# A change to a kernel

A Trainium2 kernel in Tile. Each change is traced through the code before it is run; then its result is given, and at the end why.

## The inputs

From the reference program:

~~~python
D_MODEL = 1024
BATCH = 1
SEQ = 512
DEPTH = 1
N_MEM = 256
RMS_EPS = 1e-6
GN_EPS = 1e-5
ATT_HEADS = 8
ATT_HEAD_DIM = 64
ATT_WIDTH = ATT_HEADS * ATT_HEAD_DIM
ROT_DIM = ATT_HEAD_DIM // 4
ROPE_THETA = 500000.0
DILATED_PATTERNS = ((128, 1), (512, 4), (2048, 16))
RET_HEADS = 4
RET_HEAD_DIM = 128
RET_WIDTH = RET_HEADS * RET_HEAD_DIM
RET_CHUNK = 128
RET_ROPE_THETA = 10000.0
MIX_WIDTH = ATT_WIDTH + RET_WIDTH
IN_PROJ_WIDTH = 3 * ATT_WIDTH + 4 * RET_WIDTH
XATT_HEADS = 4
XATT_HEAD_DIM = D_MODEL // XATT_HEADS
FFN_HIDDEN = -(-(8 * D_MODEL) // (3 * 256)) * 256
kernel_name = "hymba_dilated_retention_hybrid_layer"
_drawn_inputs = setup_inputs
def setup_inputs(seed: int = 0) -> dict:
    key = jax.random.key(seed)
    ks = jax.random.split(key, 20)
    def w(k, shape, fan_in):
        return jax.random.normal(k, shape, jnp.float32) * (fan_in ** -0.5)
    def gain(k, n):
        return 1.0 + 0.05 * jax.random.normal(k, (DEPTH, n), jnp.float32)
    return {
        "x": jax.random.normal(ks[0], (BATCH, SEQ, D_MODEL), jnp.float32),
        "mem": jax.random.normal(ks[1], (BATCH, N_MEM, D_MODEL), jnp.float32),
        "pre_mix_g": gain(ks[2], D_MODEL),
        "post_mix_g": gain(ks[3], D_MODEL),
        "w_in": w(ks[4], (DEPTH, D_MODEL, IN_PROJ_WIDTH), D_MODEL),
        "attn_gn_g": gain(ks[5], ATT_WIDTH),
        "ret_gn_g": gain(ks[6], RET_WIDTH),
        "w_out": w(ks[7], (DEPTH, MIX_WIDTH, D_MODEL), MIX_WIDTH),
        "pre_mem_g": gain(ks[8], D_MODEL),
        "post_mem_g": gain(ks[9], D_MODEL),
        "mem_norm_g": gain(ks[10], D_MODEL),
        "w_q_mem": w(ks[11], (DEPTH, D_MODEL, D_MODEL), D_MODEL),
        "w_kv_mem": w(ks[12], (DEPTH, D_MODEL, 2 * D_MODEL), D_MODEL),
        "w_o_mem": w(ks[13], (DEPTH, D_MODEL, D_MODEL), D_MODEL),
        "pre_ffn_g": gain(ks[14], D_MODEL),
        "post_ffn_g": gain(ks[15], D_MODEL),
        "w_gate_up": w(ks[16], (DEPTH, D_MODEL, 2 * FFN_HIDDEN), D_MODEL),
        "w_down": w(ks[17], (DEPTH, FFN_HIDDEN, D_MODEL), FFN_HIDDEN),
    }
def setup_inputs(seed=0):
    import zlib
    import numpy as np
    out = dict(_drawn_inputs(seed))
    spreads = {}
    factors = {'ret_gn_g': 2.731}
    for name, (base, spread) in spreads.items():
        noise = np.random.default_rng([zlib.crc32(name.encode()), seed]).standard_normal(out[name].shape)
        drawn = base * np.exp(spread * noise) if base else spread * noise
        out[name] = __import__('jax').numpy.asarray(drawn.astype(out[name].dtype))
    for name, factor in factors.items():
        out[name] = (out[name] * factor).astype(out[name].dtype)
    return out
~~~

## The kernel

This version passes the check below.

~~~python
import math
from contextlib import ExitStack
import numpy as np
import concourse.bass as bass
import concourse.tile as tile
from concourse import mybir
from concourse.masks import make_identity
from concourse._compat import with_exitstack
F32 = mybir.dt.float32
F32R = mybir.dt.float32r
BF16 = mybir.dt.bfloat16
I32 = mybir.dt.int32
AF = mybir.ActivationFunctionType
ALU = mybir.AluOpType
AX = mybir.AxisListType
P = 128
D = 1024
S = 512
NM = 256
KT = D // P
TB = S // P
AH, AD = 8, 64
RH, RD = 4, 128
ROT = 16
XH, XD = 4, 256
FF = 2816
FT = FF // P
EPS = 1e-6
GN_EPS = 1e-5
PATTERNS = ((128, 1), (512, 4), (2048, 16))
NEG = -1.0e30
@with_exitstack
def hybrid_layer(ctx, tc, t, out):
    nc = tc.nc
    cp = ctx.enter_context(tc.tile_pool(name="cp", bufs=1))
    up = ctx.enter_context(tc.tile_pool(name="up", bufs=21))
    rawp = ctx.enter_context(tc.tile_pool(name="rawp", bufs=2))
    wk = ctx.enter_context(tc.tile_pool(name="wk", bufs=4))
    sm = ctx.enter_context(tc.tile_pool(name="sm", bufs=4))
    psp = ctx.enter_context(tc.tile_pool(name="psp", bufs=8, space=bass.MemoryType.PSUM))
    cnt = [0]
    def uname(p):
        cnt[0] += 1
        return f"{p}{cnt[0]}"
    def bank(name):
        return psp.tile([P, 512], F32, tag="ps", name=uname(name))
    def unit(name, dt=F32):
        return up.tile([P, 2048], dt, tag="u", name=uname(name))
    def pair(name):
        return unit(name + "h", F32R), unit(name + "l", F32R)
    def work(name):
        return wk.tile([P, 512], F32, tag="w2k", name=uname(name))
    def row(name):
        return wk.tile([P, D], F32, tag="w4k", name=uname(name), bufs=2)
    def junk():
        return wk.tile([P, D], BF16, tag="junk", name=uname("junk"), bufs=1)
    def small(shape, name):
        big = math.prod(shape[1:]) > 8
        return sm.tile(shape, F32, tag="big" if big else "tiny", name=uname(name), bufs=2 if big else 32)
    def cut(pr, *idx):
        return pr[0][idx], pr[1][idx]
    def part(pr, c0, n):
        return pr[0][:, c0:c0 + n], pr[1][:, c0:c0 + n]
    def mm3(o, sta, mov, start, stop):
        (sh, sl), (mh, ml) = sta, mov
        nc.tensor.matmul(o, lhsT=sh, rhs=mh, start=start, stop=False)
        nc.tensor.matmul(o, lhsT=sh, rhs=ml, start=False, stop=False)
        nc.tensor.matmul(o, lhsT=sl, rhs=mh, start=False, stop=stop)
    def split(src, hi, lo, scale=None):
        if scale is None:
            nc.scalar.copy(hi, src)
            nc.vector.tensor_sub(lo, src, hi.bitcast(F32))
        else:
            nc.scalar.mul(hi, src, scale)
            nc.vector.scalar_tensor_tensor(lo, src, scale, hi.bitcast(F32), op0=ALU.mult, op1=ALU.subtract)
    chunks = [(name, i) for name, idx in (
        ("w_in", range(14)), ("w_kv", range(8)), ("w_out", (2, 3, 0, 1)), ("w_q", range(4)), ("w_o", range(4)),
        ("w_gu", range(FT)), ("w_dn", range(FT // 2))) for i in idx]
    loaded = {}
    def load(pieces=1, swap=False):
        key = chunks.pop(0)
        src = t[key[0]][key[1]]
        raw = rawp.tile([P, 2048], F32, tag="raw", name=uname("raw"))
        w = pair("w")
        n = 2048 // pieces
        for i in range(pieces):
            c = slice(i * n, (i + 1) * n)
            nc.sync.dma_start(raw[:, c], src[:, c])
        n = 2048 // max(2, pieces)
        for i in range(max(2, pieces)):
            c = slice(i * n, (i + 1) * n)
            if swap and i == 0:
                nc.vector.tensor_copy(w[0][:, c], raw[:, c])
                nc.vector.tensor_sub(w[1][:, c], raw[:, c], w[0][:, c].bitcast(F32))
            else:
                split(raw[:, c], w[0][:, c], w[1][:, c])
        loaded[key] = w
    def take(name, i, ahead=2):
        while (name, i) not in loaded:
            load()
        while chunks and len(loaded) - 1 < ahead:
            load()
        return loaded.pop((name, i))
    def ahead(name, i):
        while (name, i) in chunks:
            load()
    def rsqrt(v, n, name, e=None):
        e = e or nc.vector
        y = small([P, n], name + "y")
        w = small([P, n], name + "w")
        if n == 1:
            nv = small([P, 1], name + "n")
            e.tensor_scalar(y.bitcast(I32), v.bitcast(I32), -0.5, 1597463007.0, op0=ALU.mult, op1=ALU.add)
            e.tensor_scalar_mul(nv, v, -0.5)
            for _ in range(3):
                e.tensor_scalar(w, y, y, nv, op0=ALU.mult, op1=ALU.mult)
                e.tensor_scalar(y, w, 1.5, y, op0=ALU.add, op1=ALU.mult)
            return y
        nc.vector.tensor_scalar(y.bitcast(I32), v.bitcast(I32), -0.5, 1597463007.0, op0=ALU.mult, op1=ALU.add)
        for _ in range(3):
            nc.vector.tensor_mul(w, y, y)
            nc.vector.scalar_tensor_tensor(w, w, -0.5, v, op0=ALU.mult, op1=ALU.mult)
            nc.vector.scalar_tensor_tensor(y, w, 1.5, y, op0=ALU.add, op1=ALU.mult)
        return y
    def row_rstd(rows, n, width, name, eps=EPS, e=None):
        ss = small([P, n], name + "s")
        for i, r in enumerate(rows):
            nc.scalar.activation(junk()[:, :width], r, AF.Square, accum_out=ss[:, i:i + 1])
        v = small([P, n], name + "v")
        (e or nc.vector).tensor_scalar(v, ss, 1.0 / width, eps, op0=ALU.mult, op1=ALU.add)
        return rsqrt(v, n, name, e)
    def load_rows(name):
        x = [unit("x") for _ in range(2)]
        for i in range(2):
            nc.sync.dma_start(x[i].rearrange("p (b d) -> p b d", b=2),
                              t["x"][i * 256:(i + 1) * 256, :].rearrange("(b p) d -> p b d", p=P))
        return [x[b // 2][:, (b % 2) * D:(b % 2 + 1) * D] for b in range(TB)]
    def load_gain(name):
        g = wk.tile([P, D], F32, tag="g", name=uname("g"), bufs=2)
        src = t[name]
        nc.sync.dma_start(g, bass.AP(tensor=src.tensor, offset=src.offset, ap=[[0, P], [1, D]]))
        return g
    def bcast_row(col, n, dst):
        ps = bank("bc")
        for b in range(n):
            dg = wk.tile([P, P], F32, tag="diag", name=uname("diag"), bufs=1)
            nc.vector.tensor_scalar_mul(dg, ident, col[:, b:b + 1])
            nc.tensor.matmul(ps[:, b * P:(b + 1) * P], lhsT=ones, rhs=dg, start=True, stop=True)
        nc.vector.tensor_copy(dst, ps[:, :n * P])
    gT = cp.tile([P, 3, KT], F32, name="gT")
    nc.scalar.dma_start(gT, t["gT"])
    hT = [pair("hT") for _ in range(2)]
    def hx(k, c0, n):
        return part(hT[k // 4], (k % 4) * S + c0, n)
    def load_xT(k, between=None):
        raw = work("xraw")
        nc.sync.dma_start(raw, t["xT"][:, k, :])
        if between:
            between()
        split(raw, *hx(k, 0, S), gT[:, 0, k:k + 1])
    ident = cp.tile([P, P], F32, name="ident")
    ones = cp.tile([P, P], F32, name="ones")
    nc.gpsimd.memset(ones, 1.0)
    make_identity(nc, ident)
    nc.scalar.mul(junk()[:, :1], ones[:, :1], ones[:, :1])
    load_xT(0, lambda: load(4, True))
    load_xT(1)
    load_xT(2)
    load_xT(3)
    load(2)
    for k in range(4, KT):
        load_xT(k)
    load()
    x = load_rows("x")
    load()
    w_rqk = [take("w_in", i, 0) for i in range(4)]
    rope = unit("rope").rearrange("p (c s) -> p c s", c=4)
    nc.sync.dma_start(rope, t["rope"])
    warm = bank("warm")
    for _ in range(10):
        nc.tensor.matmul(warm[:, :P], lhsT=ones, rhs=ones, start=True, stop=True)
    rqT, rkT = unit("rqT"), unit("rkT")
    pss = [bank("rqk") for _ in range(8)]
    def rqk(f, k):
        w = w_rqk[k // 2]
        mm3(pss[f], part(w, (k % 2) * D + f * P, P), hx(k, 0, S), k == 0, k == KT - 1)
    for k in range(4):
        for f in range(8):
            rqk(f, k)
    ahead("w_in", 4)
    rstd0 = row_rstd(x, TB, D, "r0")
    rbc = None
    for f in range(8):
        for k in range(4, KT):
            rqk(f, k)
        ps = pss[f]
        if rbc is None:
            sc = work("sc")
            nc.scalar.copy(sc, ps)
            ps = sc
            pss[0] = None
            rbc = work("rbc")
            bcast_row(rstd0, TB, rbc)
            for i in range(4):
                nc.gpsimd.tensor_mul(rope[:, i, :], rope[:, i, :], rbc)
        dst = (rqT if f % 2 == 0 else rkT)[:, (f // 2) * S:(f // 2 + 1) * S]
        t1, t2 = work("t1"), work("t2")
        nc.vector.tensor_mul(t1, ps, rope[:, 0, :])
        nc.vector.tensor_mul(t2[0:64], ps[64:128], rope[64:128, 1, :])
        nc.vector.tensor_mul(t2[64:128], ps[0:64], rope[0:64, 1, :])
        nc.gpsimd.tensor_add(dst, t1, t2)
    w_rqk.clear()
    def tok_proj(c0, name, evict):
        ws = []
        def one(b):
            if b == 0:
                ws[:] = [take("w_in", c0, 1), take("w_in", c0 + 1, 2)]
            ps = bank(name)
            for k in range(KT):
                mm3(ps, hx(k, b * P, P), part(ws[k // 4], (k % 4) * 512, 512), k == 0, k == KT - 1)
            if b == TB - 1:
                ws.clear()
            evict(b, ps)
        return [lambda b=b: one(b) for b in range(TB)]
    rv, rg = unit("rv"), unit("rg")
    def evict_rv(b, ps):
        nc.scalar.mul(rv[:, b * 512:(b + 1) * 512], ps, rstd0[:, b:b + 1])
    def evict_rg(b, ps):
        nc.scalar.activation(rg[:, b * 512:(b + 1) * 512], ps, AF.Silu, scale=rstd0[:, b:b + 1])
    for f in tok_proj(4, "rv", evict_rv):
        f()
    rtab = unit("rtab")
    nc.sync.dma_start(rtab[:, :2 * 512], t["rtab"])
    decay, xi = (rtab[:, i * 512:(i + 1) * 512].rearrange("p (h s) -> p h s", h=RH) for i in range(2))
    zeta = cp.tile([P, RH], F32, name="zeta")
    nc.sync.dma_start(zeta, t["zeta"])
    lmask = cp.tile([P, S], F32, name="lmask")
    nc.sync.dma_start(lmask, t["lmask"])
    rgs = tok_proj(6, "rg", evict_rg)
    for f in rgs[:2]:
        f()
    yT = {}
    def yx(k, c0, n):
        return part(yT[k // 4], (k % 4) * S + c0, n)
    def y_transposed(src, k):
        if k // 4 not in yT:
            yT[k // 4] = pair("yT")
        ps = bank("yt")
        for b in range(TB):
            c = b * 512 + (k % 4) * P
            nc.tensor.transpose(ps[:, b * P:(b + 1) * P], src[:, c:c + P], ident)
        split(ps, *yx(k, 0, S), gT[:, 2, k:k + 1])
    off = [0, 512, 1024, 896]
    inn, key, state = {}, {}, {}
    def ret_inner(h):
        u = unit("ret")
        inn[h] = u
        ps, kt = bank("inn"), bank("kt")
        for c in range(TB):
            s0 = slice(h * S + c * P, h * S + (c + 1) * P)
            nc.tensor.matmul(ps[:, c * P:(c + 1) * P], lhsT=rkT[:, s0], rhs=rqT[:, s0], start=True, stop=True)
        for c in range(TB - 1):
            nc.tensor.transpose(kt[:, c * P:(c + 1) * P], rkT[:, h * S + c * P:h * S + (c + 1) * P], ident)
        nc.vector.tensor_mul(u[:, :512].rearrange("p (c s) -> p c s", c=TB), ps.rearrange("p (c s) -> p c s", c=TB),
                             decay[:, h, None, :].to_broadcast([P, TB, P]))
        nc.scalar.mul(u[:, 512:896], kt[:, :384], zeta[:, h:h + 1])
        nc.gpsimd.tensor_mul(u[:, 896:1280].rearrange("p (c s) -> p c s", c=TB - 1),
                             rqT[:, h * S + P:(h + 1) * S].rearrange("p (c s) -> p c s", c=TB - 1),
                             xi[:, h, None, :].to_broadcast([P, TB - 1, P]))
    def ret_state(h):
        u = inn[h]
        ps = bank("rs")
        for c in range(TB - 1):
            nc.tensor.matmul(ps[:, c * P:(c + 1) * P], lhsT=u[:, 512 + c * P:512 + (c + 1) * P],
                             rhs=rv[:, c * 512 + h * RD:c * 512 + (h + 1) * RD], start=True, stop=True)
        r = u[:, 1280:1664]
        nc.scalar.copy(r[:, :P], ps[:, :P])
        gamma = math.exp(P * math.log(1.0 - 2.0 ** (-5.0 - h)))
        for c in range(1, TB - 1):
            nc.vector.scalar_tensor_tensor(r[:, c * P:(c + 1) * P], r[:, (c - 1) * P:c * P], gamma,
                                           ps[:, c * P:(c + 1) * P], op0=ALU.mult, op1=ALU.add)
    def ret_outer(h):
        ro = bank("ro")
        u = inn.pop(h)
        st = small([P, TB, 6], "rst")
        mv = small([P, TB, 2], "rmv")
        for b in range(TB):
            o = ro[:, b * P:(b + 1) * P]
            nc.tensor.matmul(o, lhsT=u[:, b * P:(b + 1) * P], rhs=rv[:, b * 512 + h * RD:b * 512 + (h + 1) * RD],
                             start=True, stop=b == 0)
            if b:
                nc.tensor.matmul(o, lhsT=u[:, 896 + (b - 1) * P:896 + b * P], rhs=u[:, 1280 + (b - 1) * P:1280 + b * P],
                                 start=False, stop=True)
        for b in range(TB):
            nc.vector.bn_stats(st[:, b, :], ro[:, b * P:(b + 1) * P])
        for b in range(TB):
            nc.vector.bn_aggr(mv[:, b, :], st[:, b, :])
        v = small([P, TB], "rvv")
        nc.vector.tensor_scalar(v, mv[:, :, 1], GN_EPS, None, op0=ALU.add)
        rs = rsqrt(v, TB, "rr")
        z = work("rz")
        nb = small([P, TB], "rnb")
        nc.gpsimd.tensor_mul(nb, mv[:, :, 0], rs)
        nc.gpsimd.tensor_scalar_mul(nb, nb, -1.0)
        for b in range(TB):
            nc.scalar.activation(z[:, b * P:(b + 1) * P], ro[:, b * P:(b + 1) * P], AF.Identity,
                                 bias=nb[:, b:b + 1], scale=rs[:, b:b + 1])
        rgh = rg.rearrange("p (b h d) -> p b h d", b=TB, h=RH)[:, :, h, :]
        nc.gpsimd.tensor_mul(rgh, z.rearrange("p (b d) -> p b d", b=TB), rgh)
    def ret_out(h):
        y_transposed(rg, 4 + h)
    qk = [unit("qk", F32R) for _ in range(4)]
    kl = unit("kl", F32R)
    av = unit("av")
    ha, hb = slice(0, 64), slice(64, 128)
    def split_q(f, v):
        for i, (h, g) in enumerate(((ha, hb), (hb, ha))):
            o = qk[f][:, i * S:(i + 1) * S]
            nc.scalar.copy(o[h], v[h])
            nc.vector.tensor_sub(o[g], v[h], o[h].bitcast(F32))
    def split_k(f, v):
        for i, (h, g) in enumerate(((ha, hb), (hb, ha))):
            o = qk[f][:, (2 + i) * S:(3 + i) * S]
            nc.scalar.copy(o[h], v[h])
            nc.vector.tensor_sub(kl[h, f * S:(f + 1) * S], v[h], o[h].bitcast(F32))
            nc.scalar.copy(o[g], o[h].bitcast(F32))
    hr = ROT // 2
    swap = [*range(hr, ROT), *range(hr), *range(ROT, 32)]
    late = []
    def flush():
        while late:
            fn, f, v = late.pop()
            fn(f, v)
    def head_proj(c0, store, name):
        ws = {}
        def one(f):
            if f % 2 == 0:
                ws[0] = take("w_in", c0 + f // 2)
            w = ws[0]
            ps = bank(name)
            for k in range(KT):
                mm3(ps, part(w, k * 256 + (f % 2) * P, P), hx(k, 0, S), k == 0, k == KT - 1)
            t1, t2 = work("t1"), work("t2")
            nc.vector.tensor_mul(t1, ps, rope[:, 2, :])
            nc.vector.stream_shuffle(t2, ps, swap)
            e = nc.vector if f == 3 else nc.gpsimd
            e.tensor_mul(t2, t2, rope[:, 3, :])
            e.tensor_add(t1, t1, t2)
            flush()
            late.append((store, f, t1))
        return [lambda f=f: one(f) for f in range(4)]
    def evict_av(b, ps):
        nc.scalar.mul(av[:, b * 512:(b + 1) * 512], ps, rstd0[:, b:b + 1])
    scale = AD ** -0.5
    poff = [512 + 384, 1024, 512, 0]
    sbank = [(2, 0), (2, 256), (1, 0), (0, 0)]
    pts, pTs, oTb, lsum = {}, {}, {}, {}
    ya = unit("ya")
    def att_scores(h):
        pr, hh = h // 2, h % 2
        rows = slice(hh * 64, hh * 64 + 64)
        if hh == 0:
            lsum[pr] = small([P, TB, 2], "al")
        l = lsum[pr]
        pt = unit("p")
        mx = small([P, TB], "amx")
        nm = small([P, TB], "anm")
        bk = [bank("s") for _ in range(3)]
        for qb in (3, 2, 0, 1):
            n = (qb + 1) * P
            nn = max(n, 256)
            c = qk[pr][:, hh * S + qb * P:hh * S + (qb + 1) * P]
            ps = bk[sbank[qb][0]][:, sbank[qb][1]:sbank[qb][1] + nn]
            nc.tensor.matmul(ps, lhsT=c, rhs=qk[pr][:, (2 + hh) * S:(2 + hh) * S + nn], start=True, stop=False)
            nc.tensor.matmul(ps, lhsT=c[rows], rhs=kl[rows, pr * S:pr * S + nn], start=False, stop=True)
        for qb in (3, 2, 0, 1):
            n = (qb + 1) * P
            ps = bk[sbank[qb][0]][:, sbank[qb][1]:sbank[qb][1] + n]
            nc.vector.tensor_tensor_reduce(pt[:, poff[qb]:poff[qb] + n], ps, lmask[:, S - n:S], scale,
                                           -3.0e38, ALU.add, ALU.max, mx[:, qb:qb + 1])
        nc.vector.tensor_scalar_mul(nm, mx, -1.0)
        for qb in (3, 2, 0, 1):
            c = slice(poff[qb], poff[qb] + (qb + 1) * P)
            nc.scalar.activation(pt[:, c], pt[:, c], AF.Exp, bias=nm[:, qb:qb + 1], scale=1.0,
                                 accum_out=l[:, qb, hh:hh + 1])
        pts[h] = pt
    def att_transposes(h):
        pt = pts.pop(h)
        u = unit("pT")
        bk = [bank("ptr") for _ in range(3)]
        for kb in (0, 1, 3, 2):
            ps = bk[off[kb] // 512]
            for qb in range(kb, TB):
                o = off[kb] % 512 + (qb - kb) * P
                nc.tensor.transpose(ps[:, o:o + P], pt[:, poff[qb] + kb * P:poff[qb] + (kb + 1) * P], ident)
        nc.scalar.copy(u[:, 0:512], bk[0])
        nc.vector.tensor_copy(u[:, 512:1024], bk[1])
        nc.scalar.copy(u[:, 1024:1280], bk[2][:, :256])
        pTs[h] = u
    def att_values(h):
        pr, hh = h // 2, h % 2
        rows = slice(hh * 64, hh * 64 + 64)
        if hh == 0:
            oTb[pr] = bank("oT")
        u = pTs.pop(h)
        for kb in range(TB):
            nc.tensor.matmul(oTb[pr][rows, kb * P:S], lhsT=av[:, kb * 512 + h * AD:kb * 512 + (h + 1) * AD],
                             rhs=u[:, off[kb]:off[kb] + S - kb * P], start=kb == 0, stop=kb == TB - 1)
        if hh == 1:
            ot = work("ot")
            nc.scalar.copy(ot, oTb.pop(pr))
            oTb[pr] = ot
    def att_norm(pr):
        ot = oTb.pop(pr)
        l = lsum.pop(pr)
        ps = bank("otr")
        for b in range(TB):
            nc.tensor.transpose(ps[:, b * P:(b + 1) * P], ot[:, b * P:(b + 1) * P], ident)
        sq = work("sq")
        nc.scalar.activation(sq, ps, AF.Square)
        ss = small([P, TB, 2], "ass")
        nc.vector.tensor_reduce(ss, sq.rearrange("p (b h d) -> p b h d", b=TB, h=2), axis=AX.X, op=ALU.add)
        l2 = small([P, TB, 2], "al2")
        nc.vector.tensor_mul(l2, l, l)
        nc.vector.tensor_scalar_mul(l2, l2, EPS)
        v = small([P, TB * 2], "avv")
        nc.vector.scalar_tensor_tensor(v.rearrange("p (b h) -> p b h", b=TB), ss, 1.0 / AD, l2,
                                       op0=ALU.mult, op1=ALU.add)
        rs = rsqrt(v, TB * 2, "ar").rearrange("p (b h) -> p b h", b=TB)
        y = ya.rearrange("p (b q h d) -> p b q h d", b=TB, q=4, h=2)[:, :, pr]
        nc.vector.tensor_tensor(y,
                                ps.rearrange("p (b h d) -> p b h d", b=TB, h=2),
                                rs[:, :, :, None].to_broadcast([P, TB, 2, AD]), op=ALU.mult)
    def att_out(pr):
        y_transposed(ya, pr)
    mem = {}
    def mem_prepare():
        raw = rawp.tile([P, KT, NM], F32, tag="raw", name=uname("memTr"))
        nc.sync.dma_start(raw, t["memT"])
        m = pair("memT")
        for k in range(KT):
            split(raw[:, k, :], *part(m, k * NM, NM), gT[:, 1, k:k + 1])
        mem["T"] = m
        mem["k"], mem["v"] = pair("kT"), pair("vm")
    def mem_stats():
        mrow = rawp.tile([P, 2, D], F32, tag="raw", name=uname("mrow"))
        nc.sync.dma_start(mrow, t["mem"].rearrange("(b p) d -> p b d", p=P))
        mem["r"] = row_rstd([mrow[:, b, :] for b in range(2)], 2, D, "rm")
        mem["bc"] = cp.tile([P, NM], F32, name="mbc")
        bcast_row(mem["r"], 2, mem["bc"])
    def mem_keys(f):
        if f % 2 == 0:
            mem["w"] = take("w_kv", f // 2, 1)
        ps = bank("mk")
        for k in range(KT):
            mm3(ps[:, :NM], part(mem["w"], k * 256 + (f % 2) * P, P), part(mem["T"], k * NM, NM), k == 0, k == KT - 1)
        kf = work("kf")
        nc.vector.tensor_mul(kf[:, :NM], ps[:, :NM], mem["bc"])
        hi, lo = part(mem["k"], f * NM, NM)
        nc.scalar.copy(hi, kf[:, :NM])
        nc.gpsimd.tensor_sub(lo, kf[:, :NM], hi.bitcast(F32))
    def mem_values(c, b):
        if b == 0:
            mem["w"] = [take("w_kv", 4 + 2 * c + i, i) for i in range(2)]
        ps = bank("mv")
        for k in range(KT):
            mm3(ps, part(mem["T"], k * NM + b * P, P), part(mem["w"][k // 4], (k % 4) * 512, 512), k == 0, k == KT - 1)
        vf = work("vf")
        nc.scalar.mul(vf, ps, mem["r"][:, b:b + 1])
        hi, lo = part(mem["v"], b * D + c * 512, 512)
        nc.scalar.copy(hi, vf)
        nc.gpsimd.tensor_sub(lo, vf, hi.bitcast(F32))
    aq = head_proj(8, split_q, "aq")
    ak = head_proj(10, split_k, "ak")
    ret_inner(0)
    rgs[2]()
    ret_inner(1)
    ret_state(0)
    rgs[3]()
    mem_stats()
    rest = aq + ak
    for step in ((ret_outer, 0), None, (ret_state, 1), (ret_inner, 2), None, (ret_outer, 1), (ret_state, 2), None,
                 (ret_inner, 3), (ret_outer, 2), None, (ret_state, 3), None, (ret_outer, 3)):
        if step:
            step[0](step[1])
        else:
            rest.pop(0)()
    avs = tok_proj(12, "av", evict_av)
    for f in rest:
        f()
    avs[0]()
    flush()
    avs[1]()
    att_scores(0)
    avs[2]()
    att_scores(1)
    avs[3]()
    mem_prepare()
    fill = [lambda f=f: mem_keys(f) for f in range(8)] + [lambda c=c, b=b: mem_values(c, b) for c in range(2) for b in range(2)]
    def filler(n=1):
        for _ in range(n):
            if fill:
                fill.pop(0)()
    for i in range(AH):
        if i != 1:
            att_transposes(i)
        if i:
            filler()
        if i % 2 == 0 and i >= 2:
            att_norm(i // 2 - 1)
        if i + 2 < AH:
            att_scores(i + 2)
        if i == 0:
            att_transposes(1)
        if i % 3 == 2:
            filler()
        att_values(i)
    x = load_rows("x")
    g1 = load_gain("post_mix_g")
    ret_out(0)
    att_norm(3)
    ret_out(1)
    filler()
    ret_out(2)
    ret_out(3)
    for p in range(3):
        att_out(p)
    ahead("w_out", 2)
    filler(9)
    att_out(3)
    w_out = {c: take("w_out", c, 0) for c in (2, 3, 0, 1)}
    def residual(pss, b, g, e=None, cuts=((0, 512), (512, 512))):
        e = e or nc.vector
        ss = small([P, len(cuts)], "ps")
        z = row("z")
        v = small([P, 1], "pv")
        for i, (c0, n) in enumerate(cuts):
            c = slice(c0, c0 + n)
            ps = pss[c0 // 512][:, c0 % 512:c0 % 512 + n]
            nc.scalar.activation(junk()[:, :n], ps, AF.Square, accum_out=ss[:, i:i + 1])
            e.tensor_scalar(v, ss[:, i:i + 1], 1.0 / D, v if i else EPS, op0=ALU.mult, op1=ALU.add)
            nc.vector.tensor_mul(z[:, c], ps, g[:, c])
        rs = rsqrt(v, 1, "pr", e)
        for c0, n in cuts:
            c = slice(c0, c0 + n)
            nc.vector.scalar_tensor_tensor(x[b][:, c], z[:, c], rs, x[b][:, c], op0=ALU.mult, op1=ALU.add)
    def normed(b, g, e=None):
        rs = row_rstd([x[b]], 1, D, "nr", e=e)
        h = row("h")
        nc.vector.scalar_tensor_tensor(h, x[b], rs, g, op0=ALU.mult, op1=ALU.mult)
        return h
    def transposed(src, dst, nt, c0):
        for half in range(2):
            ps = bank("tp")
            for j in range(4):
                k = half * 4 + j
                nc.tensor.transpose(ps[:, j * P:(j + 1) * P], src[:, k * P:(k + 1) * P], ident)
            d = [a.rearrange("p (k s) -> p k s", s=nt)[:, half * 4:half * 4 + 4, c0:c0 + P] for a in dst(half)]
            split(ps.rearrange("p (k s) -> p k s", k=4), *d)
    order = (4, 5, 6, 7, 0, 1, 2, 3)
    def out_proj(bs, lhs, ws, ks, name, outer, mid=None):
        pss = {b: [bank(name) for _ in range(2)] for b in bs}
        def one(b, n, i):
            k = ks[i]
            mm3(pss[b][n], lhs(k, b), part(ws[k // 2], (k % 2) * D + n * 512, 512), i == 0, i == KT - 1)
        for c in range(outer):
            for b in bs:
                for n in range(2):
                    for i in (2 * c, 2 * c + 1):
                        one(b, n, i)
        for b in bs:
            for n in range(2):
                if mid and (b, n) == (bs[-1], 1 if len(bs) == 1 else 0):
                    mid()
                for i in range(2 * outer, KT):
                    one(b, n, i)
        return pss
    def y_lhs(k, b):
        return yx(k, b * P, P)
    g2 = load_gain("pre_mem_g")
    HT = 2
    h2 = {}
    def mix_half(hf, mid=None):
        bs = (2 * hf, 2 * hf + 1)
        pss = out_proj(bs, y_lhs, w_out, order, "o1", 2, mid)
        hs = []
        for b in bs:
            e = nc.gpsimd if b == 3 else nc.vector
            residual(pss[b], b, g1, e)
            hs.append(normed(b, g2, e))
        return hs
    def to_half(hs, hf, store):
        p = pair("hh")
        for i, h in enumerate(hs):
            transposed(h, lambda half: p, 256, i * P)
        store[hf] = p
    hs0 = mix_half(0)
    hs1 = mix_half(1, lambda: to_half(hs0, 0, h2))
    w_out.clear()
    wq = [take("w_q", c, 0) for c in range(4)]
    qT, pT, oT = {}, {}, {}
    def query(hf, f):
        if f == 0:
            qT[hf] = pair("qT")
        ps = bank("q")
        for k in range(KT):
            mm3(ps[:, :256], part(wq[f // 2], k * 256 + (f % 2) * P, P), part(h2[hf], k * 256, 256), k == 0, k == KT - 1)
        split(ps[:, :256], *part(qT[hf], f * 256, 256))
    xs = XD ** -0.5
    pms = {}
    def x_scores(b):
        hf, c0 = b // 2, (b % 2) * P
        pm = row("pm")
        l = small([P, XH], "xl")
        mx = small([P, XH], "xm")
        nm = small([P, XH], "xn")
        rl = small([P, XH], "xr")
        kT = mem["k"]
        for hp in range(2):
            ps = bank("xs")
            for h in (2 * hp, 2 * hp + 1):
                for d in range(2):
                    f = 2 * h + d
                    mm3(ps[:, (h % 2) * NM:(h % 2 + 1) * NM], part(qT[hf], f * 256 + c0, P), part(kT, f * NM, NM),
                        d == 0, d == 1)
            c = slice(2 * hp, 2 * hp + 2)
            nc.vector.tensor_reduce(mx[:, c], ps.rearrange("p (h m) -> p h m", h=2), axis=AX.X, op=ALU.max)
            nc.vector.tensor_scalar_mul(nm[:, c], mx[:, c], -xs)
            for h in (2 * hp, 2 * hp + 1):
                nc.scalar.activation(pm[:, h * NM:(h + 1) * NM], ps[:, (h % 2) * NM:(h % 2 + 1) * NM], AF.Exp,
                                     bias=nm[:, h:h + 1], scale=xs, accum_out=l[:, h:h + 1])
            nc.vector.reciprocal(rl[:, c], l[:, c])
            for h in (2 * hp, 2 * hp + 1):
                m = slice(h * NM, (h + 1) * NM)
                nc.vector.tensor_scalar_mul(pm[:, m], pm[:, m], rl[:, h:h + 1])
        pms[b] = pm
    def x_transposes(b):
        hf = b // 2
        if b % 2 == 0:
            pT[hf] = pair("xpT")
        transposed(pms.pop(b), lambda half: pT[hf], 256, (b % 2) * P)
    def x_values(hf):
        oT[hf] = pair("oTx")
        v = mem["v"]
        for f in range(8):
            h = f // 2
            ps = bank("xo")
            for m in range(2):
                mm3(ps[:, :256], part(v, m * D + f * P, P), part(pT[hf], (2 * h + m) * 256, 256), m == 0, m == 1)
            split(ps[:, :256], *part(oT[hf], f * 256, 256))
        del pT[hf]
    def o_lhs(k, b):
        return part(oT[b // 2], k * 256 + (b % 2) * P, P)
    for f in range(8):
        query(0, f)
    to_half(hs1, 1, h2)
    for f in range(4):
        query(1, f)
    x_scores(0)
    query(1, 4)
    query(1, 5)
    x_scores(1)
    query(1, 6)
    query(1, 7)
    h2.clear()
    wo = [take("w_o", c, 0) for c in range(4)]
    g3 = load_gain("post_mem_g")
    x_transposes(0)
    x_scores(2)
    x_transposes(1)
    x_scores(3)
    x_values(0)
    x_transposes(2)
    nat = tuple(range(KT))
    g4 = load_gain("pre_ffn_g")
    h3 = [pair("h3") for _ in range(2)]
    def mem_block(b, mid=None):
        residual(out_proj((b,), o_lhs, wo, nat, "o2", 0, mid)[b], b, g3, nc.gpsimd)
        return normed(b, g4, nc.gpsimd)
    def h3_block(h, b):
        transposed(h, lambda half: [a.rearrange("p (k s) -> p k s", k=4) for a in h3[half]], S, b * P)
    def to_h3(h, b):
        for half in range(2):
            ps = bank("tp")
            for j in range(4):
                k = half * 4 + j
                nc.tensor.transpose(ps[:, j * P:(j + 1) * P], h[:, k * P:(k + 1) * P], ident)
            d = [a.rearrange("p (k s) -> p k s", k=4)[:, :, b * P:(b + 1) * P] for a in h3[half]]
            split(ps.rearrange("p (k s) -> p k s", k=4), *d)
    h = mem_block(0, lambda: x_transposes(3))
    x_values(1)
    ha = mem_block(1)
    to_h3(h, 0)
    hb = mem_block(2)
    to_h3(ha, 1)
    hc = mem_block(3)
    af = []
    def gx(k, c0, n):
        return part(h3[k // 4], (k % 4) * S + c0, n)
    def gate_up(w, pg, pu, c0, n):
        for j, ps in enumerate((pg, pu)):
            for k in range(KT):
                mm3(ps[:, c0:c0 + n], part(w, k * 256 + j * P, P), gx(k, c0, n), k == 0, k == KT - 1)
    def swish(f, pg, pu):
        sg = work("sg")
        nc.scalar.activation(sg, pg, AF.Silu)
        if f % 4 == 0:
            af.append(unit("af"))
        nc.vector.tensor_mul(af[-1][:, (f % 4) * S:(f % 4 + 1) * S], sg, pu)
    first = []
    for f in range(2):
        w, pg, pu = take("w_gu", f), bank("g"), bank("u")
        gate_up(w, pg, pu, 0, 256)
        if f == 0:
            to_h3(hb, 2)
        first.append((w, pg, pu))
    to_h3(hc, 3)
    for f, (w, pg, pu) in enumerate(first):
        gate_up(w, pg, pu, 256, 256)
        swish(f, pg, pu)
    first.clear()
    for f in range(2, FT):
        w, pg, pu = take("w_gu", f), bank("g"), bank("u")
        gate_up(w, pg, pu, 0, S)
        swish(f, pg, pu)
    g5 = load_gain("post_ffn_g")
    aT = {}
    def split_a(i):
        hi, lo = pair("a")
        for j in range(min(4, FT - 4 * i)):
            c = slice(j * S, (j + 1) * S)
            nc.scalar.copy(hi[:, c], af[i][:, c])
            nc.gpsimd.tensor_sub(lo[:, c], af[i][:, c], hi[:, c].bitcast(F32))
        aT[i] = hi, lo
    pss = [[bank("dn") for _ in range(2)] for _ in range(TB)]
    NL = 4
    halves = ((0, 512), (512, 512))
    cuts = [halves] * TB
    def down(b, c0, n, k, w):
        mm3(pss[b][c0 // 512][:, c0 % 512:c0 % 512 + n], part(aT[k // 4], (k % 4) * S + b * P, P),
            part(w, (k % 2) * D + c0, n), k == 0, k == FT - 1)
    for c in range(FT // 2 - NL):
        if c % 2 == 0:
            split_a(c // 2)
        w = take("w_dn", c)
        for b in range(TB):
            for c0, n in cuts[b]:
                for k in (2 * c, 2 * c + 1):
                    down(b, c0, n, k, w)
    for i in range(len(af)):
        if i not in aT:
            split_a(i)
    ws = [take("w_dn", c, 0) for c in range(FT // 2 - NL, FT // 2)]
    for b in range(TB):
        for c0, n in cuts[b]:
            for k in range(FT - 2 * NL, FT):
                down(b, c0, n, k, ws[k // 2 - (FT // 2 - NL)])
        residual(pss[b], b, g5, cuts=cuts[b])
        for i, (c0, n) in enumerate(cuts[b]):
            (nc.sync, nc.scalar)[i % 2].dma_start(out[b * P:(b + 1) * P, c0:c0 + n], x[b][:, c0:c0 + n])
def _constants():
    f = np.float32
    pos = np.arange(S).astype(f)
    def table(dim, theta):
        inv = (f(theta) ** (-(np.arange(0, dim, 2).astype(f) / f(dim)))).astype(f)
        ang = pos[:, None] * inv[None, :]
        return np.cos(ang).astype(f), np.sin(ang).astype(f)
    rope = np.zeros((P, 4, S), f)
    cos, sin = table(RD, 10000.0)
    rope[:64, 0], rope[64:, 0] = cos.T, cos.T
    rope[:64, 1], rope[64:, 1] = sin.T, -sin.T
    cos, sin = table(ROT, 500000.0)
    rope[:, 2] = 1.0
    for r in (0, 64):
        rope[r:r + 8, 2], rope[r + 8:r + 16, 2] = cos.T, cos.T
        rope[r:r + 8, 3], rope[r + 8:r + 16, 3] = -sin.T, sin.T
    log_g = np.log(f(1.0) - f(2.0) ** (f(-5.0) - np.arange(RH, dtype=f))).astype(f)
    n = np.arange(P, dtype=f)
    rel = n[None, None, :] - n[:, None, None]
    decay = np.where(rel >= 0, np.exp(log_g[None, :, None] * np.maximum(rel, 0)), 0) * RD ** -0.5
    xi = np.broadcast_to(np.exp(log_g[:, None] * (n + 1)), (P, RH, P))
    rtab = np.concatenate([decay.reshape(P, -1), xi.reshape(P, -1)], axis=1)
    zeta = np.exp(log_g[None, :] * (P - 1 - n[:, None])) * RD ** -0.5
    d = np.arange(P)[:, None] + (S - P) - np.arange(S)[None, :]
    cnt = sum(((d >= 0) & (d <= w) & (d % r == 0)).astype(np.int64) for w, r in PATTERNS)
    lmask = np.where(cnt > 0, np.log(np.maximum(cnt, 1)) / AD ** -0.5, NEG)
    return {"rope": rope, "rtab": np.ascontiguousarray(rtab, f), "zeta": np.ascontiguousarray(zeta, f), "lmask": np.ascontiguousarray(lmask, f)}
def _layout(inp):
    a = {k: np.asarray(v) for k, v in inp.items()}
    def cols(w, c0):
        return w[:, c0:c0 + 256].reshape(KT, P, 256).transpose(1, 0, 2).reshape(P, 2048)
    def tiles(w, ca, cb):
        return np.concatenate([w[:, ca:ca + P].reshape(KT, P, P), w[:, cb:cb + P].reshape(KT, P, P)], axis=2) \
            .transpose(1, 0, 2).reshape(P, 2048)
    def wide(w, c0, half):
        return w[half * 512:(half + 1) * 512, c0:c0 + 512].reshape(4, P, 512).transpose(1, 0, 2).reshape(P, 2048)
    def rows(w):
        n = w.shape[0] // 256
        return w.reshape(n, 2, P, w.shape[1]).transpose(0, 2, 1, 3).reshape(n, P, 2048)
    wi = a["w_in"][0]
    rqk = np.concatenate([wi[:, c0 + h * P:c0 + (h + 1) * P] for h in range(RH) for c0 in (1536, 2048)], axis=1)
    w_in = list(rows(rqk))
    for c0 in (2560, 3072):
        w_in += [wide(wi, c0, 0), wide(wi, c0, 1)]
    for c0 in (0, 512):
        w_in += [cols(wi, c0), cols(wi, c0 + 256)]
    w_in += [wide(wi, 1024, 0), wide(wi, 1024, 1)]
    kv = a["w_kv_mem"][0]
    w_kv = [cols(kv, 256 * c) for c in range(4)]
    for c0 in (1024, 1536):
        w_kv += [wide(kv, c0, 0), wide(kv, c0, 1)]
    gu = a["w_gate_up"][0]
    w_gu = [tiles(gu, f * P, FF + f * P) for f in range(FT)]
    x = a["x"][0]
    mem = a["mem"][0]
    gT = np.stack([a["pre_mix_g"][0], a["mem_norm_g"][0],
                   np.concatenate([a["attn_gn_g"][0], a["ret_gn_g"][0]])])
    return {
        "x": x, "xT": x.T.reshape(KT, P, S).transpose(1, 0, 2),
        "mem": mem, "memT": mem.T.reshape(KT, P, NM).transpose(1, 0, 2),
        "gT": gT.reshape(3, KT, P).transpose(2, 0, 1),
        "w_in": np.stack(w_in), "w_kv": np.stack(w_kv), "w_out": rows(a["w_out"][0]),
        "w_q": np.stack([cols(a["w_q_mem"][0], 256 * c) for c in range(4)]), "w_o": rows(a["w_o_mem"][0]),
        "w_gu": np.stack(w_gu), "w_dn": rows(a["w_down"][0]),
        "post_mix_g": a["post_mix_g"], "pre_mem_g": a["pre_mem_g"], "post_mem_g": a["post_mem_g"],
        "pre_ffn_g": a["pre_ffn_g"], "post_ffn_g": a["post_ffn_g"],
    }
def kernel(**inputs):
    import concourse.bacc as _bacc
    import concourse.tile as _tile
    from concourse.bass_utils import run_bass_kernel_spmd as _run
    nc = _bacc.Bacc("TRN2", target_bir_lowering=False, num_devices=1, dynamic_dma_scratch_size=1024)
    arrays, aps = {}, {}
    for name, v in {**_layout(inputs), **_constants()}.items():
        v = np.ascontiguousarray(v)
        arrays[f"in_{name}"] = v
        aps[name] = nc.dram_tensor(f"in_{name}", v.shape, mybir.dt.from_np(v.dtype), kind="ExternalInput").ap()
    out = nc.dram_tensor("out_0", (S, D), F32, kind="ExternalOutput").ap()
    with _tile.TileContext(nc) as tc:
        hybrid_layer(tc, aps, out)
    r = _run(nc, [arrays], core_ids=[0])
    return r.results[0]["out_0"].reshape(1, S, D)
~~~

## The check

Each version is built for the chip and then run in the instruction-level simulator with its race detector on. The run must end, and the outputs must be finite and agree with the reference within bounds. A version can fail by a data race, a semaphore race, a deadlock, NaN or inf, wrong values, a read of memory that it has not written, or a refusal by the build. The simulator fills memory that was never written with NaN and refuses most reads of bytes that still belong to an earlier tile. Tile gives a tile its slot at its first write; tiles of one tag take their slots in the order in which the code first writes them, while other ready work may be reordered; a deadlock over slots is found when the kernel is built.

## Change 1, to the kernel above

~~~diff
--- before.py
+++ after.py
@@ -33,9 +33,9 @@
 def hybrid_layer(ctx, tc, t, out):
     nc = tc.nc
     cp = ctx.enter_context(tc.tile_pool(name="cp", bufs=1))
-    up = ctx.enter_context(tc.tile_pool(name="up", bufs=21))
+    up = ctx.enter_context(tc.tile_pool(name="up", bufs=22))
     rawp = ctx.enter_context(tc.tile_pool(name="rawp", bufs=2))
-    wk = ctx.enter_context(tc.tile_pool(name="wk", bufs=4))
+    wk = ctx.enter_context(tc.tile_pool(name="wk", bufs=6))
     sm = ctx.enter_context(tc.tile_pool(name="sm", bufs=4))
     psp = ctx.enter_context(tc.tile_pool(name="psp", bufs=8, space=bass.MemoryType.PSUM))
     cnt = [0]
@@ -77,9 +77,30 @@
         ("w_in", range(14)), ("w_kv", range(8)), ("w_out", (2, 3, 0, 1)), ("w_q", range(4)), ("w_o", range(4)),
         ("w_gu", range(FT)), ("w_dn", range(FT // 2))) for i in idx]
     loaded = {}
+    def load_blocks(src):
+        raw = rawp.tile([P, 2048], F32, tag="raw", name=uname("raw"))
+        nc.sync.dma_start(raw, src)
+        a11, a12, a22, a21 = (raw[:, i * 512:(i + 1) * 512] for i in range(4))
+        wa, wb = pair("wa"), pair("wb")
+        sa, sb = row("sa"), row("sb")
+        s1, s2, s3, s4 = sa[:, :512], sa[:, 512:], sb[:, :512], sb[:, 512:]
+        nc.vector.tensor_add(s1, a21, a22)
+        split(raw[:, :1024], *part(wa, 0, 1024))
+        nc.gpsimd.tensor_sub(s2, s1, a11)
+        split(a22, *part(wa, 1024, 512))
+        nc.gpsimd.tensor_sub(s3, a11, a21)
+        split(s1, *part(wa, 1536, 512))
+        nc.gpsimd.tensor_sub(s4, a12, s2)
+        split(s2, *part(wb, 0, 512))
+        split(s3, *part(wb, 512, 512))
+        split(s4, *part(wb, 1024, 512))
+        return wa, wb
     def load(pieces=1, swap=False):
         key = chunks.pop(0)
         src = t[key[0]][key[1]]
+        if key[0] == "w_gu":
+            loaded[key] = load_blocks(src)
+            return
         raw = rawp.tile([P, 2048], F32, tag="raw", name=uname("raw"))
         w = pair("w")
         n = 2048 // pieces
@@ -136,7 +157,7 @@
                               t["x"][i * 256:(i + 1) * 256, :].rearrange("(b p) d -> p b d", p=P))
         return [x[b // 2][:, (b % 2) * D:(b % 2 + 1) * D] for b in range(TB)]
     def load_gain(name):
-        g = wk.tile([P, D], F32, tag="g", name=uname("g"), bufs=2)
+        g = unit("g")[:, :D]
         src = t[name]
         nc.sync.dma_start(g, bass.AP(tensor=src.tensor, offset=src.offset, ap=[[0, P], [1, D]]))
         return g
@@ -673,56 +694,104 @@
     x_transposes(2)
     nat = tuple(range(KT))
     g4 = load_gain("pre_ffn_g")
-    h3 = [pair("h3") for _ in range(2)]
+    bx, braw = {}, unit("braw").rearrange("p (i k s) -> p i k s", i=2, k=4)
+    def bview(name, c0):
+        if name not in bx:
+            bx[name] = unit("b" + name, F32R)
+        v = bx[name].rearrange("p (i k s) -> p i k s", i=2, k=4)
+        return v[:, 0, :, c0:c0 + P], v[:, 1, :, c0:c0 + P]
     def mem_block(b, mid=None):
-        residual(out_proj((b,), o_lhs, wo, nat, "o2", 0, mid)[b], b, g3, nc.gpsimd)
-        return normed(b, g4, nc.gpsimd)
-    def h3_block(h, b):
-        transposed(h, lambda half: [a.rearrange("p (k s) -> p k s", k=4) for a in h3[half]], S, b * P)
-    def to_h3(h, b):
+        e = nc.vector if b == TB - 1 else nc.gpsimd
+        residual(out_proj((b,), o_lhs, wo, nat, "o2", 0, mid)[b], b, g3, e)
+        return normed(b, g4, e)
+    def to_b(h, b):
+        c0 = (b % 2) * P
+        pv = []
         for half in range(2):
             ps = bank("tp")
             for j in range(4):
                 k = half * 4 + j
                 nc.tensor.transpose(ps[:, j * P:(j + 1) * P], h[:, k * P:(k + 1) * P], ident)
-            d = [a.rearrange("p (k s) -> p k s", k=4)[:, :, b * P:(b + 1) * P] for a in h3[half]]
-            split(ps.rearrange("p (k s) -> p k s", k=4), *d)
+            pv.append(ps.rearrange("p (k s) -> p k s", k=4))
+            if b < 2:
+                split(pv[half], *bview(("B11", "B21")[half], c0))
+                nc.scalar.copy(braw[:, half, :, c0:c0 + P], pv[half])
+        if b < 2:
+            return
+        tt = unit("t")
+        t1, t2, t3, t4 = (tt[:, i * 512:(i + 1) * 512].rearrange("p (k s) -> p k s", k=4) for i in range(4))
+        b12 = work("b12").rearrange("p (k s) -> p k s", k=4)
+        nc.vector.tensor_sub(t1, pv[0], braw[:, 0, :, c0:c0 + P])
+        nc.scalar.copy(b12, pv[0])
+        split(t1, *bview("T1", c0))
+        nc.vector.tensor_sub(t2, pv[1], t1)
+        nc.gpsimd.tensor_sub(t4, braw[:, 1, :, c0:c0 + P], t2)
+        split(t2, *bview("T2", c0))
+        nc.vector.tensor_sub(t3, pv[1], b12)
+        split(pv[1], *bview("B22", c0))
+        split(t3, *bview("T3", c0))
+        split(t4, *bview("T4", c0))
     h = mem_block(0, lambda: x_transposes(3))
     x_values(1)
     ha = mem_block(1)
-    to_h3(h, 0)
+    to_b(h, 0)
     hb = mem_block(2)
-    to_h3(ha, 1)
+    to_b(ha, 1)
     hc = mem_block(3)
     af = []
-    def gx(k, c0, n):
-        return part(h3[k // 4], (k % 4) * S + c0, n)
-    def gate_up(w, pg, pu, c0, n):
-        for j, ps in enumerate((pg, pu)):
-            for k in range(KT):
-                mm3(ps[:, c0:c0 + n], part(w, k * 256 + j * P, P), gx(k, c0, n), k == 0, k == KT - 1)
-    def swish(f, pg, pu):
-        sg = work("sg")
-        nc.scalar.activation(sg, pg, AF.Silu)
+    prods = {1: (0, 0, "B11"), 2: (0, 512, "B21"), 4: (0, 1024, "T4"), 5: (0, 1536, "T1"),
+             6: (1, 0, "T2"), 7: (1, 512, "T3"), 3: (1, 1024, "B22")}
+    H = S // 2
+    def product(i, w, ps, start=True):
+        u, c0, name = prods[i]
+        for k in range(4):
+            x_ = bx[name][:, k * H:(k + 1) * H], bx[name][:, 1024 + k * H:1024 + (k + 1) * H]
+            mm3(ps, part(w[u], c0 + k * P, P), x_, start and k == 0, k == 3)
+    ffn = {}
+    def ffn_first(f):
+        w, p, q = take("w_gu", f), bank("p"), bank("q2")
+        product(1, w, p[:, :H])
+        s1, c = work("s1"), work("c")
+        nc.scalar.copy(s1[:, :H], p[:, :H])
+        ffn[f] = w, p, q, s1, c
+    def ffn_second(f):
+        w, p, q, s1, c = ffn[f]
+        product(2, w, q[:, :H])
+        nc.vector.tensor_add(c[:, :H], s1[:, :H], q[:, :H])
+    def ffn_mid(f):
+        w, p, q, s1, c = ffn[f]
+        product(5, w, q[:, H:])
+        product(6, w, p[:, :H], False)
+        nc.scalar.copy(s1[:, H:], p[:, :H])
+        product(4, w, q[:, :H])
+        nc.vector.tensor_add(c[:, H:], s1[:, H:], q[:, H:])
+    def ffn_last(f):
+        w, p, q, s1, c = ffn.pop(f)
+        product(7, w, p[:, :H], False)
+        nc.scalar.copy(s1[:, :H], p[:, :H])
+        product(3, w, p[:, H:])
+        u = work("u")
+        nc.vector.tensor_add(u.rearrange("p (i s) -> p i s", i=2), q.rearrange("p (i s) -> p i s", i=2),
+                             s1[:, None, :H].to_broadcast([P, 2, H]))
+        nc.vector.tensor_add(c[:, H:], c[:, H:], p[:, H:])
+        nc.scalar.activation(c, c, AF.Silu)
         if f % 4 == 0:
             af.append(unit("af"))
-        nc.vector.tensor_mul(af[-1][:, (f % 4) * S:(f % 4 + 1) * S], sg, pu)
-    first = []
-    for f in range(2):
-        w, pg, pu = take("w_gu", f), bank("g"), bank("u")
-        gate_up(w, pg, pu, 0, 256)
-        if f == 0:
-            to_h3(hb, 2)
-        first.append((w, pg, pu))
-    to_h3(hc, 3)
-    for f, (w, pg, pu) in enumerate(first):
-        gate_up(w, pg, pu, 256, 256)
-        swish(f, pg, pu)
-    first.clear()
-    for f in range(2, FT):
-        w, pg, pu = take("w_gu", f), bank("g"), bank("u")
-        gate_up(w, pg, pu, 0, S)
-        swish(f, pg, pu)
+        nc.vector.tensor_mul(af[-1][:, (f % 4) * S:(f % 4 + 1) * S], c, u)
+    ffn_first(0)
+    ffn_second(0)
+    to_b(hb, 2)
+    ffn_first(1)
+    ffn_second(1)
+    to_b(hc, 3)
+    for f in range(FT):
+        if f > 1:
+            ffn_second(f)
+        ffn_mid(f)
+        if 1 < f + 1 < FT and f + 1 not in ffn:
+            ffn_first(f + 1)
+        ffn_last(f)
+    bx.clear()
     g5 = load_gain("post_ffn_g")
     aT = {}
     def split_a(i):
@@ -789,9 +858,9 @@
     a = {k: np.asarray(v) for k, v in inp.items()}
     def cols(w, c0):
         return w[:, c0:c0 + 256].reshape(KT, P, 256).transpose(1, 0, 2).reshape(P, 2048)
-    def tiles(w, ca, cb):
-        return np.concatenate([w[:, ca:ca + P].reshape(KT, P, P), w[:, cb:cb + P].reshape(KT, P, P)], axis=2) \
-            .transpose(1, 0, 2).reshape(P, 2048)
+    def blocks(w, ca, cb):
+        g, u = w[:, ca:ca + P].reshape(2, 4, P, P), w[:, cb:cb + P].reshape(2, 4, P, P)
+        return np.stack([g[0], g[1], u[1], u[0]]).reshape(16, P, P).transpose(1, 0, 2).reshape(P, 2048)
     def wide(w, c0, half):
         return w[half * 512:(half + 1) * 512, c0:c0 + 512].reshape(4, P, 512).transpose(1, 0, 2).reshape(P, 2048)
     def rows(w):
@@ -810,7 +879,7 @@
     for c0 in (1024, 1536):
         w_kv += [wide(kv, c0, 0), wide(kv, c0, 1)]
     gu = a["w_gate_up"][0]
-    w_gu = [tiles(gu, f * P, FF + f * P) for f in range(FT)]
+    w_gu = [blocks(gu, f * P, FF + f * P) for f in range(FT)]
     x = a["x"][0]
     mem = a["mem"][0]
     gT = np.stack([a["pre_mix_g"][0], a["mem_norm_g"][0],
~~~

### Trace

1. Hunks in order.
 - `up` goes from 21 to 22 slots. `wk` goes from 4 to 6, which governs tag `w2k`; `w4k` keeps `bufs=2`.
 - `load_blocks` is new: one `raw`, two `pair`s (four `u` tiles) and two `row`s (`w4k`) per `w_gu` chunk. `load` routes `w_gu` to it.
 - `load_gain` takes a `u` tile instead of a `g` tile.
 - `h3` is replaced by `bx` (seven `u` tiles) and `braw` (one `u` tile).
 - `mem_block(3)` moves to VectorE. `to_b` replaces `to_h3`, with a `u` tile `tt` and a `w2k` tile `b12`.
 - `gate_up` and `swish` become seven products in banks `p` and `q2`, with `s1`, `c`, `u` in `w2k`.
 - Host layout `tiles` becomes `blocks`.

2. Does the space fit? `up` is 22*8192 = 180224 bytes and `rawp` 16384. `wk` is 6*2048 + 2*4096 + 2048 + 512 = 23040. `cp` is 96 + 512 + 512 + 32 + 2048 + 1024 = 4224. `sm` is 2*96 + 32*32 = 1216. The sum is 225088. The Trainium skill gives 224 KiB active per partition, 229376 bytes; less `dynamic_dma_scratch_size=1024`, 228352 remain. About 3 KiB are spare.

3. Is the algebra right? `blocks` stacks g0, g1, u1, u0, read as `a11, a12, a22, a21`. Then s1 = a21+a22, s2 = s1-a11, s3 = a11-a21, s4 = a12-s2. On the other side t1 = B12-B11, t2 = B22-t1, t3 = B22-B12, and t4 = B21-t2, which is the negative of the usual term. `prods` offsets agree with the writes: `wa` holds a11, a12, a22, s1 at 0, 512, 1024, 1536; `wb` holds s2, s3, s4.
 The outputs: `c[:, :H]` = P1+P2, the first-half gate. `c[:, H:]` = P1+P6+P5, then +P3, the second-half gate. `u` = U3+P4 and U3+P5 with U3 = P1+P6+P7, the two up halves. The signs agree with the negated t4.

4. Do the PSUM bits hold? In bank `p`, P1 starts, then P6 and P7 go on with `start=False` at the same columns. P3 starts `p[:, H:]` only after `nc.scalar.copy(s1[:, :H], p[:, :H])`, which reads the same bank, so its bit clear comes after P7. In `q`, P2, P5 and P4 are each complete before the next start, and data are not cleared. The Trainium skill says a start clears bits, not data, so P5 survives P4's start. Every VectorE add has at most one PSUM input: `s1`, `c` and `braw` are SBUF. GpSimd's new instructions read only `raw`, `sa`, `braw` and `tt`, all SBUF.

5. How many `u` tiles does the first `take("w_gu", f)` ask for? The default is `ahead=2`. With f=0, `while (name, i) not in loaded` loads chunk 0, and `len(loaded) - 1 < ahead` runs for 0 < 2 and 1 < 2, loading chunks 1 and 2. Before the change that was 3*2 = 6 tiles. Now `wa, wb = pair("wa"), pair("wb")` makes it 3*4 = 12.

6. What else holds `u` then? `x` has two tiles, last read by the `dma_start`s to `out` after the final `residual`. `braw` is one, still read by `to_b(hc, 3)`. `B11` and `B21` were written by `to_b(h, 0)` and `to_b(ha, 1)` and are read up to the last f. The `w_o` chunks, `oT`, g3 and g4 have had their last use by `mem_block(3)`. That is 5 + 12 = 17 of 22.

7. Next in code order: the rest of `ffn_first(0)` and `ffn_second(0)` take no `u` tile. `to_b(hb, 2)` first writes `tt` (18), `T1` (19), `T2` (20), `B22` (21), `T3` (22) and `T4` (23). `T4` needs a slot when 22 are held.

8. Can any holder let go before `T4` is written? `tt` is still to be read by `split(t4, *bview("T4", c0))`. Chunk 0's `wa` is read by `product(5, ...)` and `product(4, ...)`, the latter on `T4` itself. Its `wb` is read by products 6, 7 and 3; these read all H columns of `T2`, `T3` and `B22`, whose second 128 columns come only from `to_b(hc, 3)`, and that call needs a new `tt` after `T4` in the tag's order. Chunks 1 and 2 wait for the same operands. `T1`, `T2`, `B22`, `T3`, `braw`, `B11`, `B21` and `x` all have later readers. No slot comes free.

9. Could reordering rescue it? Chunk 2's `wa` and `wb` are first written in `load_blocks`, called inside `take("w_gu", 0)`, ahead of `to_b(hb, 2)` in code. Tiles of one tag get their slots in that order, so `T4` cannot overtake them. Postponing other work does not lower the 23.

10. Does the count grow beyond that? `ffn_first(1)` pops chunk 1 and loads chunk 3, giving 16 weight tiles; with seven `bx` and two `x` that is 25 before any `af`. The slot added to `up` falls far short of the doubled prefetch.

11. The `w4k` tag has two slots too. When chunk 0 loads, `hb` and `hc` hold both, and `sa`, `sb` want two. `hb`'s transposes need only two PSUM banks, taken after p and q2, so they could be issued early and free one slot for `sa`. `sb` then needs `hc`'s slot, whose transposes follow `ffn_first(1)`. Chunk 1's `wa` first half comes from `raw`, so an out-of-order schedule could get past: banks p, q2, tp, tp, p, q2, tp, tp are exactly eight. This one depends on the schedule; in strict code order it also blocks.

12. Remaining places. The gains in `u` add g1 to g4, one tile each, around the mixing and memory stages; the FFN count already contains none of them. `g5` comes after `bx.clear()`. In `mem_block(3)`, VectorE in place of GpSimd operates on `small` and `x` tiles in SBUF, which is legal.

13. Weighing. The arithmetic, operands, PSUM bits and space close. The certain fault on every schedule is the `u` pool: 23 tiles wanted at `T4` with 22 slots, each holder waiting on work behind that allocation. The `w4k` squeeze may be met sooner, and it ends the same way. The forecast is a slot deadlock found when the kernel is built.

Verdict before the run: it deadlocks (chance of passing: 4 in 100).

### Result

The version deadlocked.

~~~text
DeadlockException: Deadlock detected!
Tile raw732_4619 (needed by I-4620, InstDMACopy from kernel.py::82) is waiting for a slot of tag 'raw' of pool 'rawp' (bufs=2); all of that tag's slots are held by raw703_4309, raw720_4497.
Tile bT4702_4306 (needed by I-4307, InstTensorCopy from kernel.py::71) is waiting for a slot of tag 'u' of pool 'up' (bufs=22); all of that tag's slots are held by bB11630_3962, bB21632_3971, bB22700_4300, bT1698_4291, bT2699_4296, bT3701_4303, braw582_3684, t696_4287, wah670_4177, wah677_4201, wah684_4225, wal671_4178, wal678_4202, wal685_4226, wbh672_4179, wbh679_4203, wbh686_4227, wbl673_4180, wbl680_4204, wbl687_4228, x364_2230, x365_2231.
Tile sa725_4503 (needed by I-4505, InstTensorTensor from kernel.py::87) is waiting for a slot of tag 'w4k' of pool 'wk' (bufs=2); all of that tag's slots are held by sa708_4315, sb709_4316.
If the tiles on a line above must be live at the same time, raise bufs= for their tag or give some of them another tag.
  line 908, in kernel: with _tile.TileContext(nc) as tc:
~~~

## Trying a fix

Steps 5 to 8 found this fault: `bT4702` is the 23rd tile, and the 22 holders are six more `b` and `t` tiles, `braw`, two `x` and twelve of `wa` and `wb`. The lines for `raw` and `w4k` belong to chunks queued behind it.

~~~diff
--- before.py
+++ after.py
@@ -750,5 +750,5 @@
     ffn = {}
     def ffn_first(f):
-        w, p, q = take("w_gu", f), bank("p"), bank("q2")
+        w, p, q = take("w_gu", f, 0), bank("p"), bank("q2")
         product(1, w, p[:, :H])
         s1, c = work("s1"), work("c")
~~~

With `ahead` 0, `T4` is tile 15, and the second `tt` makes 19. Later, two chunks, seven `bx`, two `x` and five `af` make 22; the sixth `af` is written after chunk 20's last product, so it can reuse a slot. That peak has no spare. The two `w4k` slots still rely on early transposes, which the failing run evidently managed. Space is unchanged. Wrong values, masked until now, remain a smaller risk. Chance of passing: 83 in 100.

The patched version stopped with an error in the simulator.

~~~text
RuntimeError: I-4354: start=False matmul into p676_4199 outside an open accumulation group in that PSUM bank (none started, already stopped, or the data belongs to another group): missing start=True?
~~~

### A second try, on top of the first

The first fault is gone: the build finished, and the simulator now meets a second one that it hid. `p676_4199` is likely the bank `p` of f=0, since its number follows the names of chunk 0's tiles. There `product(1, ...)` starts the group and closes it, because `mm3` gets `k == 3` as stop. `ffn_mid` then calls `product(6, w, p[:, :H], False)`, whose first matmul has no start and finds the group already stopped. `product(7, ...)` makes the same slip in `ffn_last`. One repair is to close each product and sum elsewhere. It is chosen: it relies on no read of an unfinished group. `s1` already holds each partial sum, so VectorE can add to it.

~~~diff
--- before.py
+++ after.py
@@ -762,12 +762,12 @@
         w, p, q, s1, c = ffn[f]
         product(5, w, q[:, H:])
-        product(6, w, p[:, :H], False)
-        nc.scalar.copy(s1[:, H:], p[:, :H])
+        product(6, w, p[:, :H])
+        nc.vector.tensor_add(s1[:, H:], s1[:, :H], p[:, :H])
         product(4, w, q[:, :H])
         nc.vector.tensor_add(c[:, H:], s1[:, H:], q[:, H:])
     def ffn_last(f):
         w, p, q, s1, c = ffn.pop(f)
-        product(7, w, p[:, :H], False)
-        nc.scalar.copy(s1[:, :H], p[:, :H])
+        product(7, w, p[:, :H])
+        nc.vector.tensor_add(s1[:, :H], s1[:, H:], p[:, :H])
         product(3, w, p[:, H:])
         u = work("u")
~~~

Each of the seven products now starts and stops its own group. `s1[:, H:]` becomes P1+P6 and `s1[:, :H]` becomes P1+P6+P7, as before. P6 overwrites P1 only after the copy has read it, and each add has one PSUM input. No tile is added, so the slot counts stand. What remains is the accuracy of the seven-product scheme against the bounds, and any later fault still hidden. Chance of passing: 88 in 100.

The patched version passed the check.

The last run confirms that the two patches together build and pass; the patched version was not run on a chip. They cure both faults for the check, giving up the prefetch of two more `w_gu` chunks and the PSUM accumulation of products 6 and 7 onto product 1. "six more `b` and `t` tiles" is wrong in the first try: there are seven, `B11`, `B21`, `B22`, `T1`, `T2`, `T3` and t.

## Why change 1 failed

The rule for the first fault comes from the check's text: tiles of tag `u` get their slots in the order of their first writes, so a tile cannot pass those prefetched before it in the code. Before the change, `w = pair("w")` took two tiles per chunk, so the three chunks of the first `take` took six.

The second fault has its own rule, from the simulator's message: a matmul with `start=False`, as this kernel issues it, must fall in an accumulation group that is still open in its bank. Product 1 ended its group with stop at `k == 3`, yet products 6 and 7 went on from it. Before the change, `gate_up` ran each sum as one group, from `k == 0` to `k == KT - 1`.

By the Trainium skill's PSUM page, the last-matmul flag has no observable effect on trn2, so P1's written-bits stay set and P6 would add there. This second objection is the checker's rule about groups, so the second patch meets that rule and mends no fault that the data on trn2 would show.

On a chip. The build stops while the instructions are being ordered, so no program exists and nothing reaches a chip.

The trace in hindsight. Steps 5, 7 and 8 decided the first run, and their counts hold. Step 4 let `start=False` pass after a stopped group, and step 13 called the PSUM bits closed: right for the data on trn2, but not for the simulator, which refused the version once the deadlock was gone.

Step 11's doubt is settled for these schedules. In the first run the `w4k` slots were held by tiles of the fourth chunk, so `hb` and `hc` had given theirs up. The patched version keeps `sa` and `sb` in `w4k` and builds. Step 2's space sum was not contradicted. Step 12 counts `x` among the tiles that `mem_block(3)` moves to VectorE; `e` works on `small` tiles alone, which does not touch the verdict.

To carry over. When a change makes each prefetched item take more tiles of a shared tag, multiply by the number of items that the first `take` loads, the wanted one included (here three). Then add every tile still awaiting a reader, up to the last tile that must be written before any holder can be released. When sums continue across products, also check, for the simulator's rule, that no product stops the group that a later one adds to with `start=False`.
